# A change to a kernel

A Trainium2 kernel in raw Bass. Each change is traced through the code before it is run; then its result is given, and at the end why.

## The inputs

From the reference program:

~~~python
D_MODEL = 1024
BATCH = 1
SEQ = 256
DEPTH = 1
CHUNK = 64
Q_BLOCK = 128
DSA_HEADS = 8
DSA_HEAD_DIM = D_MODEL // DSA_HEADS
IDX_HEADS = 8
IDX_DIM = 64
IDX_TOPK_MAX = 256
GLA_HEADS = 4
GLA_DK = D_MODEL // 2 // GLA_HEADS
GLA_DV = D_MODEL // GLA_HEADS
GATE_RANK = 16
GATE_TAU = 16.0
N_EXPERTS = 32
TOP_K = 4
D_FF = D_MODEL
SWIGLU_LIMIT = 7.0
SWIGLU_ALPHA = 1.702
EXPERT_BLOCK = 128
EPS = 1e-6
IN_SIZES = (DSA_HEADS * DSA_HEAD_DIM, DSA_HEADS * DSA_HEAD_DIM, DSA_HEADS * DSA_HEAD_DIM,
            IDX_HEADS * IDX_DIM, IDX_DIM, IDX_HEADS,
            GLA_HEADS * GLA_DK, GLA_HEADS * GLA_DK, GLA_HEADS * GLA_DV, GLA_HEADS * GLA_DV,
            GATE_RANK, D_MODEL, D_MODEL)
IN_WIDTH = sum(IN_SIZES)
kernel_name = 'hybrid_dsa_gla_moe_adaln_block'
_drawn_inputs = setup_inputs
def setup_inputs(seed: int = 0) -> dict:
    key = jax.random.key(seed)
    ks = jax.random.split(key, 24)
    D = D_MODEL
    def nrm(k, shape, scale):
        return jax.random.normal(k, shape, jnp.float32) * scale
    return {
        'x': nrm(ks[0], (BATCH, SEQ, D), 1.0),
        'c': nrm(ks[1], (BATCH, D), 1.0),
        'w_ada': nrm(ks[2], (DEPTH, D, 6 * D), D ** -0.5),
        'b_ada': nrm(ks[3], (DEPTH, 6 * D), 0.02),
        'norm1_g': 1.0 + nrm(ks[4], (DEPTH, D), 0.02),
        'w_in': nrm(ks[5], (DEPTH, D, IN_WIDTH), D ** -0.5),
        'w_gate_lr': nrm(ks[6], (DEPTH, GATE_RANK, GLA_HEADS * GLA_DK), GATE_RANK ** -0.5),
        'b_gate': nrm(ks[7], (DEPTH, GLA_HEADS * GLA_DK), 0.1),
        'gla_norm_g': 1.0 + nrm(ks[8], (DEPTH, GLA_DV), 0.02),
        'w_branch_a': nrm(ks[9], (DEPTH, DSA_HEADS * DSA_HEAD_DIM, D), (DSA_HEADS * DSA_HEAD_DIM) ** -0.5),
        'w_branch_b': nrm(ks[10], (DEPTH, GLA_HEADS * GLA_DV, D), (GLA_HEADS * GLA_DV) ** -0.5),
        'w_out': nrm(ks[11], (DEPTH, D, D), D ** -0.5),
        'norm2_g': 1.0 + nrm(ks[12], (DEPTH, D), 0.02),
        'router_w': nrm(ks[13], (DEPTH, D, N_EXPERTS), D ** -0.5),
        'router_b': nrm(ks[14], (DEPTH, N_EXPERTS), 0.01),
        'w_gate_up': nrm(ks[15], (DEPTH, N_EXPERTS, D, 2 * D_FF), D ** -0.5),
        'b_gate_up': nrm(ks[16], (DEPTH, N_EXPERTS, 2 * D_FF), 0.02),
        'w_down': nrm(ks[17], (DEPTH, N_EXPERTS, D_FF, D), D_FF ** -0.5),
        'b_down': nrm(ks[18], (DEPTH, N_EXPERTS, D), 0.02),
        'final_g': 1.0 + nrm(ks[19], (D,), 0.02),
    }
def setup_inputs(seed=0):
    import zlib
    import numpy as np
    out = dict(_drawn_inputs(seed))
    spreads = {}
    factors = {'gla_norm_g': 3.889,
     'b_gate_up': 6.732,
     'b_down': 8.0,
     'final_g': 7.897,
     'router_b': 3.764}
    for name, (base, spread) in spreads.items():
        noise = np.random.default_rng([zlib.crc32(name.encode()), seed]).standard_normal(out[name].shape)
        drawn = base * np.exp(spread * noise) if base else spread * noise
        out[name] = __import__('jax').numpy.asarray(drawn.astype(out[name].dtype))
    for name, factor in factors.items():
        out[name] = (out[name] * factor).astype(out[name].dtype)
    return out
~~~

## The kernel

This version passes the check below. Parts that the changes do not touch are left out, as marked.

~~~python
import itertools
import math
from contextlib import ExitStack
import concourse.bass as bass
from concourse import mybir
F32 = mybir.dt.float32
I32 = mybir.dt.int32
BF16 = mybir.dt.bfloat16
ALU = mybir.AluOpType
ACT = mybir.ActivationFunctionType
AX = mybir.AxisListType
ds = bass.ds
P = 128
CHUNK = 64
# ... lines 15 to 17 left out
TOP_K = 4
LIMIT = 7.0
ALPHA = 1.702
GATE_MOST = LIMIT / (1.0 + math.exp(-ALPHA * LIMIT))
HIDDEN = -1.0e30
GONE = -3.0e38
PAD = -2.0e38
SLOTS = 64
PLAN = (
# ... lines 27 to 35 left out
    + [("ya0", "A"), ("ya1", "A"), ("lg4", "V"), ("lg5", "V"), ("gb2", "V"), ("gb3", "V")]
    + [(f"pt{i}", "A") for i in range(2, 6)] + [(f"o{i}", "V") for i in range(4)] + [("ya2", "A"), ("ya3", "A")]
    + [("ga0", "A"), ("ga1", "A"), ("ga2", "A"), ("ga3", "A"), ("ab0", "V")]
    + [(f"yT{i}", "A") for i in range(4)] + [("gm0", "A"), ("gm1", "A"), ("ab1", "V")]
# ... lines 40 to 46 stand in the diff
FIRST = ["ada0", "ada1", "ada2", "colA", "xT0", "xT2", "ada3", "colB", "xT1", "xT3"]
TAKEN = [(name, TAKER[name]) for name in FIRST] + PLAN[10:]
OUT_COUNT = {name: 1 + sum(1 for _, w in TAKEN[:n] if w == who) for n, (name, who) in enumerate(TAKEN)}
# ... lines 50 to 59 left out
def hybrid_block(nc, x, c, w_ada, b_ada, norm1_g, w_in, w_gate_lr, b_gate, gla_norm_g, w_branch_a, w_branch_b, w_out,
                 norm2_g, router_w, router_b, w_gate_up, b_gate_up, w_down, b_down, final_g, out):
    _, T, D = x.shape
    TT, KT = T // P, D // P
# ... lines 64 to 69 left out
    E = w_gate_up.shape[1]
    MAXB = E + T * TOP_K // SLOTS
# ... lines 72 to 84 left out
    with ExitStack() as ctx:
        KB = 1024
        base = 16512
        def sb(name, at_kb, shape, dt=F32):
            return nc.alloc_sbuf_tensor_at(name, shape, dt, offset=base + int(at_kb * KB))
        def sem(name):
            return ctx.enter_context(nc.semaphore(name))
# ... lines 92 to 102 left out
        S = [None, sb("S1", 72, [P, GH * DV]), sb("S2", 84, [P, GH * DV]), sb("S3", 92, [P, GH * DV])]
# ... lines 104 to 145 left out
        ident = sb("ident", 194, [P, P])
        ones = sb("ones", 194.5, [P, P])
        inv32 = sb("inv32", 195, [P, P])
        stack = sb("stack", 197.0, [P, 32])
        before = sb("before", 195.5, [P, P])
# ... lines 151 to 155 left out
        def small(name, shape, dt=F32):
            n = 1
            for s in shape[1:]:
                n *= s
            t = sb(name, m_at[0], shape, dt)
            m_at[0] += (n * 4 + 31) // 32 * 32 / KB
            assert base + m_at[0] * KB <= 229368
            return t
# ... lines 164 to 181 left out
        rt_a = small("rt_a", [P, 8])
        rt_b = small("rt_b", [P, 8])
        lg = sb("lg", 184, [P, TT, E + TOP_K])
# ... lines 185 to 217 stand in the diff
        gt2q = sb("gt2q", 149.75, [P, 512])
        pick = sb("pick", 151.75, [P, TT, SLOTS], BF16)
        part = [sb(f"part{i}", at, [P, TT, D], BF16) for i, at in enumerate((120, 124, 190))]
# ... lines 221 to 223 left out
        xg = sb("xg", 128, [P, 4, P])
        gx = sb("gx", 130, [P, 512])
        gcl = sb("gcl", 132, [P, 512])
        sig = sb("sig", 134, [P, 512])
        act_t = sb("act_t", 138, [P, 512])
        actT = sb("actT", 140, [P, 4, P])
        ysb = sb("ysb", 142, [P, 512])
        sel = sb("sel", 144, [P, TT, SLOTS])
        selw = sb("selw", 144.5, [P, TT, 2, SLOTS])
        selwT = sb("selwT", 145.5, [P, T])
        wT = sb("wT", 147, [P, P])
        esel = sb("esel", 148, [3 * E, SLOTS], BF16)
# ... lines 236 to 239 left out
        bank = [ctx.enter_context(nc.psum_tensor(f"bank{i}", [P, 512], F32)) for i in range(8)]
        sum_bank = [[bank[6], bank[7]], [bank[0], bank[1]]]
        gu_bank = [bank[4], bank[3]]
        x_bank, a_bank = bank[2], bank[5]
        tile_full = sem("tile_full")
        out_act = sem("out_act")
        out_dve = sem("out_dve")
        piece_in = [sem(f"piece_in{i}") for i in range(NP2)]
        x_in, wsm_in, wgl_in, late_in = (sem(n) for n in ("x_in", "wsm_in", "wgl_in", "late_in"))
        param_in, param_full, param_out = (sem(n) for n in ("param_in", "param_full", "param_out"))
        g2_in, fg_in, brow_in = sem("g2_in"), sem("fg_in"), sem("brow_in")
        modq_ready = sem("modq_ready")
        pool_step, dve_step, act_step = sem("pool_step"), sem("dve_step"), sem("act_step")
        consts_ready = sem("consts_ready")
        gain1_ready = sem("gain1_ready")
        csig_ready, silc_ready, xss_ready, xvar_ready, xroot_ready, xn_ready = (
            sem(n) for n in ("csig_ready", "silc_ready", "xss_ready", "xvar_ready", "xroot_ready", "xn_ready"))
        softp_ready, gsum_ready, gexp_ready, gdiff_ready, gdec_ready, kd_ready = (
            sem(n) for n in ("softp_ready", "gsum_ready", "gexp_ready", "gdiff_ready", "gdec_ready", "kd_ready"))
        rel_used, at_masked, s_ready = sem("rel_used"), sem("at_masked"), sem("s_ready")
        nmx_ready, exp_ready, prob_ready, gsig_ready = sem("nmx_ready"), sem("exp_ready"), sem("prob_ready"), sem("gsig_ready")
# ... lines 261 to 267 stand in the diff
        x2_kept, x2_back = sem("x2_kept"), sem("x2_back")
        gu_in = [sem(f"gu_in{j}") for j in range(8)]
        dn_in = [sem(f"dn_in{j}") for j in range(4)]
        bgu_in, bd_in = sem("bgu_in"), sem("bd_in")
        gu_used = [sem(f"gu_used{j}") for j in range(8)]
        dn_used = [sem(f"dn_used{j}") for j in range(3)]
        bias3_ready = sem("bias3_ready")
        part_ready, left_ready, gate_ready, esel_ready, scaled_act, scaled_dve = (sem(n) for n in ("part_ready", "left_ready", "gate_ready", "esel_ready", "scaled_act", "scaled_dve"))
        sel_ready, gath_full, gx_out, gxT_full, xg_out = (
            sem(n) for n in ("sel_ready", "gath_full", "gx_out", "gxT_full", "xg_out"))
        selw_ready, selwT_full, selw_out = sem("selw_ready"), sem("selwT_full"), sem("selw_out")
        gu_full, gcl_ready, ucl_ready, sig_ready, gs_ready, act_ready = (
            sem(n) for n in ("gu_full", "gcl_ready", "ucl_ready", "sig_ready", "gs_ready", "act_ready"))
        actT_full, actT_out, y_full, y_out, sc_full = (
            sem(n) for n in ("actT_full", "actT_out", "y_full", "y_out", "sc_full"))
        numbers_ready, zrow_ready = sem("numbers_ready"), sem("zrow_ready")
        iota_ready, add_done, last_full = sem("iota_ready"), sem("add_done"), sem("last_full")
        fss_ready, fvar_ready, froot_ready, rs_ready, stored = (
            sem(n) for n in ("fss_ready", "fvar_ready", "froot_ready", "rs_ready", "stored"))
        def tile(name):
            return bank[NUMBER[name] % 8]
        def wait_tile(eng, name):
            eng.wait_ge(tile_full, NUMBER[name] + 1)
# ... lines 291 to 295 left out
        def wait_out(eng, name):
            eng.wait_ge(out_act if TAKER[name] == "A" else out_dve, OUT_COUNT[name])
        class Steps:
# ... lines 299 to 305 left out
            def settle(self):
                self.eng.wait_ge(*self.last)
        block = ctx.enter_context(nc.Block())
        @block.sync
        def _(sp):
            def load_expert_piece(e, j):
                if j < 8:
                    w = w_gate_up[0, e, (j // 2) * 2 * P:(j // 2 + 1) * 2 * P, :].rearrange("(p r) n -> p r n", r=2)
                    sp.dma_start(gu_slot[j][:], w[:, j % 2, :]).then_inc(gu_in[j], 16)
                else:
                    i = j - 8
                    w = w_down[0, e, (i // 2) * 4 * P:(i // 2 + 1) * 4 * P, :].rearrange("(p r) n -> p r n", r=4)
                    sp.dma_start(dn_slot[i][:], w[:, 2 * (i % 2):2 * (i % 2) + 2, :]).then_inc(dn_in[i], 16)
            def land(e, n):
                w, rows, r = ((w_gate_up, slice(n * 2 * P, (n + 1) * 2 * P), 2) if n < 4 else
                              (w_down, slice((n - 4) * 4 * P, (n - 3) * 4 * P), 4))
                src = w[0, e, rows, :] if isinstance(e, int) else w[0, ds(e, 1), rows, :].rearrange("a p n -> (a p) n")
                sp.dma_start(landing[n % 3][:].rearrange("p a n -> p (a n)"),
                             src.rearrange("(p r) n -> p (r n)", r=r)).then_inc(unit_landed[n], 16)
            for n, (kind, i, last) in enumerate(PIECES):
                if n >= NP2:
                    wait_read(sp, PIECES[n - NP2][2])
                sp.dma_start(piece[n % NP2][:], piece_source(kind, i)).then_inc(piece_in[n % NP2], 16)
                if n == 3:
                    sp.dma_start(wsm[:, :, 0:96], columns(w_in, col["ki"], 96)).then_inc(wsm_in, 16)
                    sp.dma_start(wsm[:, :, 96:P], columns(w_in, col["lr"], 32)).then_inc(wsm_in, 16)
                if n == 4:
                    sp.dma_start(wgl[:], w_gate_lr[0]).then_inc(wgl_in, 16)
                if n == 7:
                    sp.dma_start(gng[:], gla_norm_g[0:1, :].to_broadcast([P, DV])).then_inc(late_in, 16)
                    sp.dma_start(wr[:], router_w[0].rearrange("(k p) n -> p k n", p=P)).then_inc(late_in, 16)
                    sp.dma_start(rb[:], router_b[0:1, :]).then_inc(late_in, 16)
                if kind in ("wa", "wb"):
                    wait_tile(sp, "o3")
                    load_expert_piece(0, 8 + 2 * (kind == "wb") + i)
            for j in range(8):
                user = [last for n, (_, _, last) in enumerate(PIECES) if n % NP2 == j // 2][-1]
                wait_read(sp, user)
                load_expert_piece(0, j)
            second_unit_in_place = [gu_in[1], gu_in[3], gu_in[5], gu_in[7], dn_in[1], dn_in[3]]
            for t in range(TT):
                sp.wait_ge(x2_ready, 2 * t + 2)
                sp.dma_start(x2_store[t * P:(t + 1) * P, :], xs[:, t, :]).then_inc(x2_kept, 16)
            sp.wait_ge(h2_ready, 4)
            sp.wait_ge(gate_ready, 3)
            land(1, 0)
            sp.wait_ge(x2_kept, 32)
            sp.wait_ge(gath_full, 1)
            sp.wait_ge(part_ready, 3 * TT)
# ... lines 355 to 369 stand in the diff
            sp.wait_ge(second_unit_in_place[4], 16 * E)
            sp.dma_start(xs[:], x2_store.rearrange("(t p) n -> p t n", p=P)).then_inc(x2_back, 16)
            for t in range(TT):
                for q in range(2):
                    cols_ = slice(512 * q, 512 * q + 512)
                    sp.wait_ge(scaled_dve if t else scaled_act, q + 1)
                    sp.dma_start(out[0, t * P:(t + 1) * P, cols_], final[:, t, cols_]).then_inc(stored, 16)
            sp.wait_ge(stored, 32 * TT)
        @block.gpsimd
        def _(pool):
# ... lines 380 to 405 left out
            pool.dma_start(sc2g[:], norm2_g[0:1, :].to_broadcast([P, D])).then_inc(g2_in, 16)
            for part, dst in ((2, gt1), (3, sh2), (5, gt2), (4, fgb)):
                pool.dma_start(dst[:], b_ada[0:1, part * D:(part + 1) * D].to_broadcast([P, D])).then_inc(brow_in, 16)
# ... lines 409 to 414 left out
            step(nc.gpsimd.iota(steps8[:], [[SLOTS, T // SLOTS]], base=0, channel_multiplier=0,
                                allow_small_or_imprecise_dtypes=True))
            step.settle()
            step(nc.gpsimd.memset(steps8[:, 0:1], -1.0))
            for i in range(3):
# ... lines 420 to 426 stand in the diff
            for q in range(2):
                step.settle()
                step(nc.gpsimd.tensor_copy(gt2q[64 * q:64 * q + 64, :], gt2[64 * q:64 * q + 64, 512 * q:512 * q + 512]), gate_ready)
            pool.wait_ge(bd_in, 64)
            step.settle()
            step(nc.gpsimd.tensor_tensor(bd[:], bd[:], gt2[:], ALU.mult), gate_ready)
            pool.wait_ge(tables_ready, 1)
            with pool.Fori(1, E) as e:
                free = pool.value_load(table_used[0:1, ds(e, 1)], min_val=1, max_val=MAXB + 1)
                for j in range(12):
                    place, there, used = ((gu_slot[j][:], gu_in[j], gu_used[j]) if j < 8 else
# ... lines 438 to 440 left out
                    nc.gpsimd.tensor_copy(place, landing[j // 2 % 3][:, j % 2, :]).then_inc(there, 16)
        @block.scalar
        def _(act):
# ... lines 444 to 450 left out
            def take(name, *ops):
                wait_tile(act, name)
                for n, (o, i, f, kw) in enumerate(ops):
                    ins = A(o, i, f, **kw)
                    if n == len(ops) - 1:
                        step(ins, out_act)
                    else:
                        step(ins)
# ... lines 459 to 472 left out
            take("small", (kiT[0:64, :], tile("small")[0:64, 0:T], ACT.Copy, {}),
                 (kiT[64:P, :], tile("small")[0:64, 0:T], ACT.Copy, {}),
                 (wiT[:], tile("small")[64:64 + IH, 0:T], ACT.Copy, dict(scale=float(IH) ** -0.5)),
                 (lrT[:], tile("small")[96:96 + RANK, 0:T], ACT.Copy, {}))
# ... lines 477 to 555 left out
            for i in range(4):
                wait_tile(act, f"o{i}")
                for j in range(2):
                    step(A(ojunk[:], tile(f"o{i}")[:, j * DV:(j + 1) * DV], ACT.Square,
                           accum_out=sq[:, 2 * i + j:2 * i + j + 1]), oss_ready)
# ... lines 561 to 604 left out
            step(A(warm[:, 1:2], ident[:, 0:1], ACT.Exp))
            for t in range(TT):
                act.wait_ge(rneg_ready, t + 1)
                step(A(eexp[:, t, :], lg[:, t, 0:E], ACT.Exp, bias=nr8[:, t:t + 1]), rexp_ready)
            act.wait_ge(gath_full, 1)
# ... lines 610 to 638 stand in the diff
                    act.wait_ge(add_done, 2 * t + q + 1)
                    step.settle()
                    step(A(junk2[:, 0:512], xs[:, t, 512 * q:512 * q + 512], ACT.Square, accum_out=sq[:, 2 * q + t:2 * q + t + 1]),
# ... lines 642 to 649 left out
        def _(dve):
            V = nc.vector
            step = Steps(dve, dve_step)
            def chain(ins, signal=None):
                step(ins, signal)
                step.settle()
            def inverse_root(n, count, seen, var_ready, root_ready, first=0, done=None):
# ... lines 657 to 659 left out
                dve.wait_ge(root_ready, 1 if n > 1 else first + 1)
# ... lines 661 to 714 left out
            for t in range(TT):
                first = 2 * t * CHUNK + CHUNK
# ... lines 717 to 894 left out
            second_norm(1)
            for n, s_ in enumerate(gu_used + dn_used + [y_full]):
                step(V.memset(primer[:, n:n + 1], 0.0), s_)
# ... lines 898 to 903 stand in the diff
                chain(V.tensor_copy(lg[:, t, 0:E], tile(f"rl{t}")[:, 0:E]), out_dve)
                chain(V.max(r8[:, t, :], lg[:, t, 0:E]))
# ... lines 906 to 976 stand in the diff
                dve.wait_ge(selw_ready, g1_)
# ... lines 978 to 994 stand in the diff
                dve.wait_ge(last_full, t + 1)
                for q in range(2):
                    cols_ = slice(512 * q, 512 * q + 512)
                    step(V.tensor_tensor(xs[:, t, cols_], sum_bank[t][q][:], xs[:, t, cols_], ALU.add), add_done)
# ... lines 999 to 1009 left out
        def _(pe):
            M = nc.tensor.matmul
# ... lines 1012 to 1015 left out
            def begin(name):
                assert PLAN[filled[0]][0] == name, (PLAN[filled[0]][0], name)
                if filled[0] >= 8:
                    wait_out(pe, PLAN[filled[0] - 8][0])
                filled[0] += 1
                return tile(name)
            def full(ins):
                ins.then_inc(tile_full, 1)
# ... lines 1024 to 1060 left out
            nc.tensor.transpose(bank[7][:, 0:4 * KT + GH], param_rows[:], ident[0:4 * KT + GH, 0:4 * KT + GH]).then_inc(param_full, 1)
# ... lines 1062 to 1265 left out
            for t in range(TT):
# ... lines 1267 to 1271 left out
                for r in range(2):
                    wait_out(pe, f"hh{2 * t + r}")
                    for q in range(4):
                        k = 4 * r + q
                        ins = M(ps[32 * q:32 * q + 32, 0:P], wr[:, k, :], h2T[:, k, t * P:(t + 1) * P], start=(r == 0), stop=(r == 1))
                full(ins)
                ps = begin(f"rl{t}")
                M(ps[:, 0:E], ones[0:1, :], rb[:], start=True, stop=False)
                wait_out(pe, f"rp{t}")
                full(M(ps[:, 0:E], rpart[:, t * P:(t + 1) * P], stack[:], start=False, stop=True))
# ... lines 1282 to 1296 stand in the diff
                ins.then_inc(gath_full, 1)
            def gather_transposes(into):
                for j in range(4):
                    ins = nc.tensor.transpose(into[:, j * P:(j + 1) * P],
                                              gx[:].rearrange("p (m i r) -> p m r i", m=2, r=2)[:, j // 2, j % 2, :], ident[:])
                ins.then_inc(gxT_full, 1)
# ... lines 1303 to 1324 stand in the diff
                            start=False, stop=last)
                return ins
            def bias_rows():
                for i in range(4):
# ... lines 1329 to 1340 stand in the diff
                for k in range(KT):
                    pe.wait_ge(gu_in[k], landed)
                    for u in range(2):
                        for q in range(2):
                            cols_ = slice(1024 * u + 512 * q, 1024 * u + 512 * q + 512)
                            ins = M(gu_bank[u][64 * q:64 * q + 64, :], xg[:, k % 4, 64 * (k // 4):64 * (k // 4) + 64],
                                    gu_slot[k][:, cols_], start=(k == 0), stop=(k == KT - 1))
                    ins.then_inc(gu_used[k] if k < KT - 1 else gu_full, 1)
                    if k == 0:
                        for u in range(2):
# ... lines 1351 to 1357 stand in the diff
                    for q in range(2):
                        ins = M(x_bank[64 * q:64 * q + 64, :], pick[:, t, :], part[i][:, t, 512 * q:512 * q + 512],
                                start=(t == 0 and i == 0), stop=(t == TT - 1 and i == 2))
# ... lines 1361 to 1366 stand in the diff
                pe.wait_ge(selw_ready, g1_)
                for t in range(TT):
                    ins = nc.tensor.transpose(gu_bank[0][:, t * P:(t + 1) * P], selw[:, t, :, :].rearrange("p a s -> p (a s)"), ident[:])
                ins.then_inc(selwT_full, 1)
                pe.wait_ge(act_ready, g1_)
# ... lines 1372 to 1380 stand in the diff
                        pe.wait_ge(dn_in[f // 2], landed)
                    for q in range(2):
                        ins = M(a_bank[64 * q:64 * q + 64, :], actT[:, f % 4, 64 * (f // 4):64 * (f // 4) + 64],
# ... lines 1384 to 1392 stand in the diff
            scatter(1, last=True).then_inc(last_full, 1)
_INS = ['x', 'c', 'w_ada', 'b_ada', 'norm1_g', 'w_in', 'w_gate_lr', 'b_gate', 'gla_norm_g', 'w_branch_a', 'w_branch_b',
        'w_out', 'norm2_g', 'router_w', 'router_b', 'w_gate_up', 'b_gate_up', 'w_down', 'b_down', 'final_g']
# ... lines 1396 to 1409 left out
~~~

## The check

Each version is built for the chip and then run in the instruction-level simulator with its race detector on. The run must end, and the outputs must be finite and agree with the reference within bounds. A version can fail by a data race, a semaphore race, a deadlock, NaN or inf, wrong values, a read of memory that it has not written, or a refusal by the build. The simulator fills memory that was never written with NaN and refuses most reads of bytes that still belong to an earlier tile.

## Change 1, to the kernel above

~~~diff
--- before.py
+++ after.py
@@ -40,7 +40,7 @@
     + [("gm2", "A"), ("gm3", "A"), ("ab2", "V"), ("wa0", "V"), ("wa1", "V"), ("ab3", "V")]
     + [("wa2", "V"), ("wa3", "V"), ("ab4", "V"), ("wb0", "V"), ("wb1", "V"), ("ab5", "V")]
     + [("wb2", "V"), ("wb3", "V"), ("ab6", "V"), ("wo0", "V"), ("wo2", "V"), ("ab7", "V"), ("wo1", "V"), ("wo3", "V")]
-    + [("hh0", "A"), ("hh1", "A"), ("rp0", "A"), ("rl0", "V"), ("hh2", "A"), ("hh3", "A"), ("rp1", "A"), ("rl1", "V"), ("rt", "V"), ("te", "V"), ("wt", "A")]
+    + [("hh0", "A"), ("hh1", "A"), ("rp0", "A"), ("rl0", "V"), ("hh2", "A"), ("hh3", "A"), ("rp1", "A"), ("rl1", "V"), ("rt", "V"), ("br", "V"), ("te", "V")]
 )
 NUMBER = {name: n for n, (name, _) in enumerate(PLAN)}
 TAKER = dict(PLAN)
@@ -185,33 +185,39 @@
         lgw = sb("lgw", 184.5, [P, TT, E + TOP_K])
         r8 = sb("r8", 185, [P, TT, 8])
         nr8 = sb("nr8", 185.25, [P, TT])
-        chosen = sb("chosen", 185.5, [P, TT, E])
+        chosen = sb("chosen", 189, [P, TT, 3, E])
         eexp = sb("eexp", 185.75, [P, TT, E])
         wts = sb("wts", 186, [P, TT, E])
         wts4 = sb("wts4", 187.5, [P, TT, 2, E])
         slot_id = sb("slot_id", 186.25, [P, TT, E])
         blocks = sb("blocks", 186.5, [P, E])
         blk_t = sb("blk_t", 186.75, [P, E])
-        cum = sb("cum", 187, [P, E])
-        cumx = sb("cumx", 187.25, [P, E])
-        le = sb("le", 187.5, [MAXB + 1, E])
-        eofc = sb("eofc", 187.75, [MAXB + 1, 1])
-        eofw = sb("eofw", 149.25, [MAXB + 1, 3 * E])
         first_slot = small("first_slot", [P, TT])
+        slot0 = small("slot0", [P, TT])
         steps8 = small("steps8", [P, T // SLOTS])
         over = sb("over", 188.25, [P, E, T // SLOTS])
         rpart = sb("rpart", 152, [P, T])
-        eof = small("eof", [1, MAXB + 1])
-        need_w = small("need_w", [1, MAXB + 1])
-        table_e = small("table_e", [1, MAXB + 1], I32)
-        table_w = small("table_w", [1, MAXB + 1], I32)
-        table_used = small("table_used", [1, E], I32)
-        table_n = small("table_n", [1, 1], I32)
-        number = small("number", [P, 1])
+        table = small("table", [1, 2 * (MAXB + 1) + 2 * E + 1], I32)
+        ends = [0, MAXB + 1, 2 * (MAXB + 1), 2 * (MAXB + 1) + E, 2 * (MAXB + 1) + 2 * E, 2 * (MAXB + 1) + 2 * E + 1]
+        table_e, table_w, table_x, table_used, table_n = (table[0:1, a:b] for a, b in zip(ends, ends[1:]))
+        sorts_row = small("sorts_row", [P, E])
+        sorts_col = small("sorts_col", [3 * E, 1])
+        place_of = small("place_of", [3 * E, E])
+        key_row = sb("key_row", 187, [P, E])
+        ranks = sb("ranks", 188, [P, TT, E])
+        dump = sb("dump", 188.75, [3 * E, E])
+        over_col = sb("over_col", 187.25, [3 * E, T // SLOTS])
+        by_rank = sb("by_rank", 149.25, [E, E])
+        blocks_w = sb("blocks_w", 132, [E, 3 * E])
+        first_w = sb("first_w", 132.5, [E, P])
+        by_place = sb("by_place", 133, [E, E])
+        started = sb("started", 133.25, [3 * E, MAXB + 1])
+        blocks_col, key_col, rank_col, place_col, place16, first_col, first1, end_col = (
+            sb(n, 149.375 + i / 32, [3 * E, 1]) for i, n in enumerate(
+                ("blocks_col", "key_col", "rank_col", "place_col", "place16", "first_col", "first1", "end_col")))
         expert_no = small("expert_no", [3 * E, 1])
         of_block = small("of_block", [3 * E, MAXB + 1])
         primer = small("primer", [P, 14])
-        usedf = small("usedf", [1, E])
         iota = small("iota", [P, SLOTS])
         warm = small("warm", [P, 2])
         param_rows = sb("param_rows", 144, [4 * KT + GH, P])
@@ -261,7 +267,7 @@
         oss_ready, ovar_ready, oroot_ready, yb_ready = (sem(n) for n in ("oss_ready", "ovar_ready", "oroot_ready", "yb_ready"))
         merged_ready, x2_ready, x2ss_ready, x2var_ready, x2root_ready, h2_ready = (
             sem(n) for n in ("merged_ready", "x2_ready", "x2ss_ready", "x2var_ready", "x2root_ready", "h2_ready"))
-        eofc_ready = sem("eofc_ready")
+        ranks_ready, places_ready, wt_full, wt_out = (sem(n) for n in ("ranks_ready", "places_ready", "wt_full", "wt_out"))
         rneg_ready, rexp_ready, chosen_ready, wts_ready, tables_ready = (
             sem(n) for n in ("rneg_ready", "rexp_ready", "chosen_ready", "wts_ready", "tables_ready"))
         unit_landed = [sem(f"unit_landed{n}") for n in range(6)]
@@ -355,15 +361,20 @@
             sp.wait_ge(left_ready, 2 * TT)
             land(1, 1)
             land(1, 2)
-            def land_rest(e):
+            def expert_at(place):
+                return sp.value_load(table_x[0:1, ds(place, 1)], min_val=0, max_val=E - 1)
+            def land_rest(place):
+                expert = expert_at(place)
                 for n in range(3, 6):
-                    sp.wait_ge(second_unit_in_place[n - 3], 16 * e + 16)
-                    land(e, n)
-            with sp.Fori(1, E - 1) as e:
-                land_rest(e)
+                    sp.wait_ge(second_unit_in_place[n - 3], 16 * place + 16)
+                    land(expert, n)
+            sp.wait_ge(tables_ready, 1)
+            with sp.Fori(1, E - 1) as place:
+                land_rest(place)
+                expert = expert_at(sp.snap(place + 1))
                 for n in range(3):
-                    sp.wait_ge(second_unit_in_place[n + 3], 16 * e + 16)
-                    land(sp.snap(e + 1), n)
+                    sp.wait_ge(second_unit_in_place[n + 3], 16 * place + 16)
+                    land(expert, n)
             land_rest(E - 1)
             sp.wait_ge(second_unit_in_place[3], 16 * E)
             sp.dma_start(fgl[:], final_g.rearrange("(a n) -> a n", a=1).to_broadcast([P, D])).then_inc(fg_in, 16)
@@ -420,7 +431,19 @@
                 step(nc.gpsimd.iota(expert_no[E * i:E * (i + 1), :], [[0, 1]], base=0, channel_multiplier=1,
                                     allow_small_or_imprecise_dtypes=True))
                 step.settle()
-            step(nc.gpsimd.iota(number[:], [[0, 1]], base=0, channel_multiplier=1,
+            step(nc.gpsimd.memset(sorts_row[:], float(SLOTS)))
+            step(nc.gpsimd.memset(sorts_col[:], float(SLOTS)))
+            step.settle()
+            step(nc.gpsimd.memset(sorts_row[:, 0:2], 0.0))
+            for i in range(3):
+                step.settle()
+                step(nc.gpsimd.memset(sorts_col[E * i:E * i + 2, :], 0.0))
+            for i, first in enumerate((6, 3, 5, 2, 7, 4)):
+                step.settle()
+                step(nc.gpsimd.iota(place_of[:, 5 * i:5 * i + 5], [[6, 5]], base=first, channel_multiplier=0,
+                                    allow_small_or_imprecise_dtypes=True))
+            step.settle()
+            step(nc.gpsimd.iota(place_of[:, 30:32], [[1, 2]], base=0, channel_multiplier=0,
                                 allow_small_or_imprecise_dtypes=True), numbers_ready)
             wait_out(pool, "ab7")
             pool.wait_ge(bias3_ready, 1)
@@ -610,29 +633,33 @@
             step(A(gx[:], x_bank[:], ACT.Copy), gx_out)
             act.wait_ge(gxT_full, 1)
             step(A(xg[:].rearrange("p j s -> p (j s)"), x_bank[:], ACT.Copy), xg_out)
-            take("wt", (wT[:], tile("wt")[:, 0:P], ACT.Copy, {}))
             act.wait_ge(gate_ready, 3)
             for i in range(3):
                 for t in range(TT):
                     if i > 0:
                         act.wait_ge(left_ready, TT * (i - 1) + t + 1)
                     step(A(part[i][:, t, :], (left if i else h2)[:, t, :], ACT.Copy), part_ready)
+            act.wait_ge(wt_full, 1)
+            A(wT[:], x_bank[:, 0:P], ACT.Copy).then_inc(wt_out, 1)
             act.wait_ge(tables_ready, 1)
-            nb = act.value_load(table_n[0:1, 0:1], min_val=1, max_val=MAXB)
-            with act.Fori(0, nb) as g:
-                g1_ = act.snap(g + 1)
-                g2_ = act.snap(g + 2)
+            nb = act.value_load(table_n, min_val=E, max_val=MAXB)
+            def act_block(g1_, g2_):
                 act.wait_ge(gu_full, g1_)
                 A(sig[:], gu_bank[0][:], ACT.Sigmoid, scale=ALPHA).then_inc(sig_ready, 1)
-                act.wait_ge(gath_full, g2_)
-                A(gx[:], x_bank[:], ACT.Copy).then_inc(gx_out, 1)
+                if g2_ is not None:
+                    act.wait_ge(gath_full, g2_)
+                    A(gx[:], x_bank[:], ACT.Copy).then_inc(gx_out, 1)
                 act.wait_ge(actT_full, g1_)
                 A(actT[:].rearrange("p c s -> p (c s)"), a_bank[:], ACT.Copy).then_inc(actT_out, 1)
-                act.wait_ge(gxT_full, g2_)
-                A(xg[:].rearrange("p j s -> p (j s)"), x_bank[:], ACT.Copy).then_inc(xg_out, 1)
+                if g2_ is not None:
+                    act.wait_ge(gxT_full, g2_)
+                    A(xg[:].rearrange("p j s -> p (j s)"), x_bank[:], ACT.Copy).then_inc(xg_out, 1)
                 act.wait_ge(selwT_full, g1_)
                 act.wait_ge(sc_full, g1_)
                 A(selwT[:], gu_bank[0][:, 0:T], ACT.Copy).then_inc(selw_out, 1)
+            with act.Fori(0, act.snap(nb - 1)) as g:
+                act_block(act.snap(g + 1), act.snap(g + 2))
+            act_block(nb, None)
             step(A(warm[:, 0:1], ident[:, 0:1], ACT.Sqrt))
             for t in range(TT):
                 for q in range(2):
@@ -898,6 +925,8 @@
             step(V.memset(selwT[:], 0.0), selw_out)
             step(V.memset(ysb[:], 0.0), y_out)
             step(V.memset(zrow[:], 0.0), zrow_ready)
+            dve.wait_ge(numbers_ready, 1)
+            step(V.tensor_scalar(esel[:], ones[0:3 * E, 0:SLOTS], expert_no[:], None, ALU.is_gt), esel_ready)
             step(V.memset(lg[:, :, E:E + TOP_K], PAD))
             for t in range(TT):
                 wait_tile(dve, f"rl{t}")
@@ -906,71 +935,97 @@
                 step(V.tensor_scalar(nr8[:, t:t + 1], r8[:, t, 0:1], -1.0, None, ALU.mult), rneg_ready)
                 chain(V.memset(r8[:, t, TOP_K:8], PAD))
                 chain(V.match_replace(lgw[:, t, :], r8[:, t, :], lg[:, t, :], GONE))
-                step(V.tensor_scalar(chosen[:, t, :], lgw[:, t, 0:E], GONE, None, ALU.is_equal), chosen_ready)
+                step(V.tensor_scalar(chosen[:, t, :, :], lgw[:, t:t + 1, 0:E].to_broadcast([P, 3, E]), GONE, None, ALU.is_equal),
+                     chosen_ready)
             wait_tile(dve, "rt")
             for t in range(TT):
-                step(V.scalar_tensor_tensor(first_slot[:, t:t + 1], tile("rt")[:, t * E:t * E + 1], 1.0, chosen[:, t, 0:1],
+                step(V.scalar_tensor_tensor(first_slot[:, t:t + 1], tile("rt")[:, t * E:t * E + 1], 1.0, chosen[:, t, 0, 0:1],
                                             ALU.add, ALU.mult))
             step.settle()
             for t in range(TT):
                 ins = V.tensor_scalar(sel[:, t, :], iota[:], 1.0, first_slot[:, t:t + 1], ALU.add, ALU.is_equal)
             ins.then_inc(sel_ready, 1)
-            counts = tile("rt")[:, TT * E:TT * E + E]
-            dve.wait_ge(numbers_ready, 1)
-            chain(V.tensor_tensor(over[:], counts.unsqueeze(2).to_broadcast([P, E, T // SLOTS]),
-                                  steps8[:].unsqueeze(1).to_broadcast([P, E, T // SLOTS]), ALU.is_gt))
+            counts, counts_col = tile("rt")[:, TT * E:TT * E + E], tile("rt")[0:3 * E, (TT + 1) * E:(TT + 1) * E + 1]
+            chain(V.tensor_tensor(over_col[:], counts_col.to_broadcast([3 * E, T // SLOTS]), steps8[0:3 * E, :], ALU.is_gt))
+            step(V.tensor_tensor(over[:], counts.unsqueeze(2).to_broadcast([P, E, T // SLOTS]),
+                                 steps8[:].unsqueeze(1).to_broadcast([P, E, T // SLOTS]), ALU.is_gt))
+            chain(V.tensor_reduce(blocks_col[:], over_col[:], AX.X, ALU.add))
             chain(V.tensor_reduce(blocks[:], over[:], AX.X, ALU.add))
-            chain(V.tensor_tensor_scan(cum[:], ones[:, 0:E], blocks[:], 0.0, ALU.mult, ALU.add))
-            chain(V.tensor_scalar(le[:], cum[0:MAXB + 1, :], number[0:MAXB + 1, :], None, ALU.is_le))
-            chain(V.tensor_reduce(eofc[:], le[:], AX.X, ALU.add))
-            step(V.tensor_copy(eofw[:], eofc[:].to_broadcast([MAXB + 1, 3 * E])), eofc_ready)
-            chain(V.tensor_tensor(cumx[:], cum[:], blocks[:], ALU.subtract))
-            for t in range(TT):
-                chain(V.scalar_tensor_tensor(slot_id[:, t, :], cumx[:], float(SLOTS), tile("rt")[:, t * E:(t + 1) * E],
-                                             ALU.mult, ALU.add), out_dve if t == 1 else None)
-                chain(V.scalar_tensor_tensor(slot_id[:, t, :], slot_id[:, t, :], 1.0, chosen[:, t, :], ALU.add, ALU.mult))
-                chain(V.tensor_scalar(slot_id[:, t, :], slot_id[:, t, :], -1.0, None, ALU.add))
-            wait_tile(dve, "te")
-            step(V.tensor_scalar(of_block[:], tile("te")[0:3 * E, 0:MAXB + 1], expert_no[:], None, ALU.is_equal))
-            chain(V.tensor_scalar(eof[:], tile("te")[0:1, 0:MAXB + 1], float(E - 1), None, ALU.min), out_dve)
-            step(V.tensor_copy(table_e[:], eof[:]))
-            step(V.tensor_scalar(need_w[:], eof[:], 16.0, 16.0, ALU.mult, ALU.add))
-            chain(V.tensor_scalar(usedf[:], cumx[0:1, :], 1.0, None, ALU.add))
-            step(V.tensor_copy(table_w[:], need_w[:]))
-            step(V.tensor_copy(table_used[:], usedf[:]))
-            chain(V.tensor_copy(table_n[:], cum[0:1, E - 1:E]), tables_ready)
-            step(V.tensor_scalar(esel[:], ones[0:3 * E, 0:SLOTS], of_block[:, 0:1], None, ALU.mult), esel_ready)
+            step(V.scalar_tensor_tensor(key_col[:], blocks_col[:], sorts_col[:], expert_no[:], ALU.mult, ALU.subtract))
+            chain(V.tensor_tensor(key_row[:], blocks[:], sorts_row[:], ALU.mult))
+            chain(V.tensor_tensor(key_row[:], key_row[:], iota[:, 0:E], ALU.subtract))
+            step(V.tensor_scalar(blocks_w[:], ones[0:E, 0:3 * E], blocks_col[0:E, :], None, ALU.mult))
+            chain(V.scalar_tensor_tensor(dump[:], key_row[0:3 * E, :], key_col[:], ones[0:3 * E, 0:E], ALU.is_gt, ALU.mult,
+                                         accum_out=rank_col[:]))
+            step(V.tensor_scalar(by_rank[:], iota[0:E, 0:E], rank_col[0:E, :], None, ALU.is_equal), ranks_ready)
+            chain(V.scalar_tensor_tensor(dump[:], iota[0:3 * E, 0:E], rank_col[:], place_of[:], ALU.is_equal, ALU.mult,
+                                         accum_out=place_col[:]))
+            step(V.tensor_scalar(by_place[:], iota[0:E, 0:E], place_col[0:E, :], None, ALU.is_equal))
+            chain(V.tensor_scalar(place16[:], place_col[:], 16.0, 16.0, ALU.mult, ALU.add))
+            step(V.tensor_copy(ranks[:].rearrange("p t e -> p (t e)"), tile("rt")[:, 0:TT * E]), out_dve)
+            wait_tile(dve, "br")
+            chain(V.scalar_tensor_tensor(dump[:], place_of[:], place_col[:], tile("br")[0:3 * E, 0:E], ALU.is_lt, ALU.mult,
+                                         accum_out=first_col[:]), out_dve)
+            step(V.tensor_scalar(started[:], iota[0:3 * E, 0:MAXB + 1], first_col[:], None, ALU.is_ge))
+            chain(V.tensor_tensor(end_col[:], first_col[:], blocks_col[:], ALU.add))
+            step(V.tensor_scalar(first1[:], first_col[:], 1.0, None, ALU.add))
+            step(V.tensor_scalar(first_w[:], ones[0:E, :], first_col[0:E, :], None, ALU.mult))
+            step.settle()
+            step(V.scalar_tensor_tensor(of_block[:], iota[0:3 * E, 0:MAXB + 1], end_col[:], started[:], ALU.is_lt, ALU.mult),
+                 places_ready)
             for t in range(TT):
                 dve.wait_ge(rexp_ready, t + 1)
                 step.settle()
-                chain(V.scalar_tensor_tensor(wts[:, t, :], eexp[:, t, :], 1.0, chosen[:, t, :], ALU.mult, ALU.mult,
+                chain(V.scalar_tensor_tensor(wts[:, t, :], eexp[:, t, :], 1.0, chosen[:, t, 0, :], ALU.mult, ALU.mult,
                                              accum_out=rt_a[:, t:t + 1]))
                 chain(V.reciprocal(rt_b[:, t:t + 1], rt_a[:, t:t + 1]))
                 chain(V.tensor_scalar(wts[:, t, :], wts[:, t, :], rt_b[:, t:t + 1], None, ALU.mult))
                 step(V.tensor_copy(wts4[:, t, :, :], wts[:, t, :].unsqueeze(1).to_broadcast([P, 2, E])), wts_ready)
+            chain(V.tensor_scalar(slot0[:], first_slot[:], -1.0, None, ALU.add))
             def select(e):
                 for t in range(TT):
                     ins = V.tensor_scalar(pick[:, t, :], iota[:], slot_id[:, t, ds(e, 1)], None, ALU.is_equal)
                 ins.then_inc(sel_ready, 1)
-            def select_weights(e, g):
-                one = slice(0, 1) if isinstance(e, int) else ds(e, 1)
-                if not isinstance(e, int):
-                    V.tensor_scalar(esel[:], ones[0:3 * E, 0:SLOTS], of_block[:, g], None, ALU.mult).then_inc(esel_ready, 1)
+            def select_weights(e):
                 for t in range(TT):
-                    ins = V.tensor_scalar(selw[:, t, :, :], iota[:].unsqueeze(1).to_broadcast([P, 2, SLOTS]),
-                                          slot_id[:, t, one], wts[:, t, one], ALU.is_equal, ALU.mult)
+                    if e is None:
+                        slot, weight = slot0[:, t:t + 1], wts[:, t, 0:1]
+                    else:
+                        slot, weight = slot_id[:, t, ds(e, 1)], wts[:, t, ds(e, 1)]
+                    ins = V.tensor_scalar(selw[:, t, :, :], iota[:].unsqueeze(1).to_broadcast([P, 2, SLOTS]), slot, weight,
+                                          ALU.is_equal, ALU.mult)
                 ins.then_inc(selw_ready, 1)
-            select_weights(0, slice(0, 1))
-            dve.wait_ge(gath_full, 1)
-            for i in range(2):
+            wait_tile(dve, "te")
+            chain(V.tensor_copy(table[:], tile("te")[0:1, 0:ends[5]]), tables_ready)
+            select_weights(None)
+            def subtract_part(i):
                 for t in range(TT):
                     dve.wait_ge(part_ready, TT * i + t + 1)
                     if i:
                         dve.wait_ge(left_ready, TT)
                     step(V.tensor_tensor(left[:, t, :], (left if i else h2)[:, t, :], part[i][:, t, :], ALU.subtract), left_ready)
+            dve.wait_ge(gath_full, 1)
+            subtract_part(0)
+            for t in range(TT):
+                chain(V.scalar_tensor_tensor(slot_id[:, t, :], tile("te")[:, 256:256 + E], float(SLOTS), ranks[:, t, :],
+                                             ALU.mult, ALU.add), out_dve if t == 1 else None)
+                chain(V.scalar_tensor_tensor(slot_id[:, t, :], slot_id[:, t, :], 1.0, chosen[:, t, 0, :], ALU.add, ALU.mult))
+                chain(V.tensor_scalar(slot_id[:, t, :], slot_id[:, t, :], -1.0, None, ALU.add))
+            subtract_part(1)
             dve.wait_ge(gate_ready, 3)
-            nb = dve.value_load(table_n[0:1, 0:1], min_val=1, max_val=MAXB)
-            with dve.Fori(0, nb) as g:
+            nb = dve.value_load(table_n, min_val=E, max_val=MAXB)
+            def activation(g1_):
+                dve.wait_ge(gu_full, g1_)
+                V.tensor_scalar(gu_bank[1][:], gu_bank[1][:], LIMIT + 1.0, 1.0 - LIMIT, ALU.min, ALU.max).then_inc(ucl_ready, 1)
+                dve.wait_ge(sig_ready, g1_)
+                V.scalar_tensor_tensor(gcl[:], gu_bank[0][:], LIMIT, sig[:], ALU.min, ALU.mult).then_inc(gs_ready, 1)
+                dve.wait_ge(gs_ready, g1_)
+                dve.wait_ge(ucl_ready, g1_)
+                V.scalar_tensor_tensor(act_t[:], gcl[:], GATE_MOST, gu_bank[1][:], ALU.min, ALU.mult).then_inc(act_ready, 1)
+            def scale_y(after):
+                dve.wait_ge(y_full, after)
+                V.tensor_tensor(ysb[:], a_bank[:], gt2q[:], ALU.mult).then_inc(y_out, 1)
+            with dve.Fori(0, dve.snap(nb - 1)) as g:
                 g1_ = dve.snap(g + 1)
                 e = dve.value_load(table_e[0:1, ds(g + 1, 1)], min_val=0, max_val=E - 1)
                 dve.wait_ge(gath_full, g1_)
@@ -978,17 +1033,13 @@
                 V.tensor_scalar(iota[:], iota[:], float(SLOTS), None, ALU.add).then_inc(iota_ready, 1)
                 dve.wait_ge(iota_ready, g1_)
                 select(e)
-                dve.wait_ge(gu_full, g1_)
-                V.tensor_scalar(gu_bank[1][:], gu_bank[1][:], LIMIT + 1.0, 1.0 - LIMIT, ALU.min, ALU.max).then_inc(ucl_ready, 1)
-                dve.wait_ge(sig_ready, g1_)
-                V.scalar_tensor_tensor(gcl[:], gu_bank[0][:], LIMIT, sig[:], ALU.min, ALU.mult).then_inc(gs_ready, 1)
-                dve.wait_ge(gs_ready, g1_)
-                dve.wait_ge(ucl_ready, g1_)
-                V.scalar_tensor_tensor(act_t[:], gcl[:], GATE_MOST, gu_bank[1][:], ALU.min, ALU.mult).then_inc(act_ready, 1)
+                activation(g1_)
                 dve.wait_ge(selwT_full, g1_)
-                select_weights(e, ds(g + 1, 1))
-                dve.wait_ge(y_full, dve.snap(g + 2))
-                V.tensor_tensor(ysb[:], a_bank[:], gt2q[:], ALU.mult).then_inc(y_out, 1)
+                V.tensor_scalar(esel[:], ones[0:3 * E, 0:SLOTS], of_block[:, ds(g + 1, 1)], None, ALU.mult).then_inc(esel_ready, 1)
+                select_weights(e)
+                scale_y(dve.snap(g + 2))
+            activation(nb)
+            scale_y(dve.snap(nb + 1))
             dve.wait_ge(gu_in[0], 16 * E)
             dve.wait_ge(x2_back, 16)
             for t in range(TT):
@@ -1282,15 +1333,17 @@
             ps = begin("rt")
             keep_busy(ps, 5)
             pe.wait_ge(chosen_ready, 1)
-            M(ps[:, 0:E], before[:], chosen[:, 0, :], start=True, stop=True)
-            M(ps[:, E:3 * E], ones[:], chosen[:, 0:1, :].to_broadcast([P, 2, E]), start=True, stop=False)
+            M(ps[:, 0:E], before[:], chosen[:, 0, 0, :], start=True, stop=True)
+            M(ps[:, E:3 * E], ones[:], chosen[:, 0, 0:2, :], start=True, stop=False)
             pe.wait_ge(chosen_ready, 2)
-            M(ps[:, E:2 * E], before[:], chosen[:, 1, :], start=False, stop=False)
-            full(M(ps[:, 2 * E:3 * E], ones[:], chosen[:, 1, :], start=False, stop=True))
-            def gather(into, between):
+            M(ps[:, E:2 * E], before[:], chosen[:, 1, 0, :], start=False, stop=False)
+            M(ps[:, 2 * E:3 * E], ones[:], chosen[:, 1, 0, :], start=False, stop=True)
+            for t in range(TT):
+                ins = M(ps[0:3 * E, 3 * E:3 * E + 1], chosen[:, t, :, :].rearrange("p c e -> p (c e)"), ones[:, 0:1],
+                        start=(t == 0), stop=(t == TT - 1))
+            full(ins)
+            def gather(into):
                 for t in range(TT):
-                    if t == 1:
-                        between()
                     for q in range(2):
                         ins = M(into[64 * q:64 * q + 64, :], sel[:, t, :], h2[:, t, 512 * q:512 * q + 512],
                                 start=(t == 0), stop=(t == TT - 1))
@@ -1303,22 +1356,26 @@
             wait_out(pe, "rl0")
             keep_busy(bank[6], 3)
             pe.wait_ge(sel_ready, 1)
-            def expert_of_block():
-                ps = begin("te")
-                pe.wait_ge(eofc_ready, 1)
-                full(M(ps[0:3 * E, 0:MAXB + 1], eofw[:], ident[0:MAXB + 1, 0:MAXB + 1], start=True, stop=True))
-            gather(x_bank, expert_of_block)
+            gather(x_bank)
             pe.wait_ge(zrow_ready, 1)
             for t in range(TT):
                 for q in range(2):
                     M(sum_bank[t][q][:], zrow[0:1, 0:P], zrow[:], start=True, stop=False)
-            pe.wait_ge(tables_ready, 1)
-            nb = pe.value_load(table_n[0:1, 0:1], min_val=1, max_val=MAXB)
+            ps = begin("br")
+            pe.wait_ge(ranks_ready, 1)
+            full(M(ps[0:3 * E, 0:E], blocks_w[:], by_rank[:], start=True, stop=True))
             pe.wait_ge(gx_out, 1)
             gather_transposes(x_bank)
-            ps = begin("wt")
-            pe.wait_ge(wts_ready, TT)
-            full(nc.tensor.transpose(ps[:, 0:P], wts4[:].rearrange("p t q e -> p (t q e)"), ident[:]))
+            def block_tables():
+                ps = begin("te")
+                pe.wait_ge(places_ready, 1)
+                for (a, b), which, rows in zip(zip(ends, ends[1:]), (expert_no, place16, expert_no, first1, blocks_col),
+                                               (of_block, of_block, by_place, by_place, ones)):
+                    M(ps[0:1, a:b], which[0:E, :], rows[0:E, 0:b - a], start=True, stop=True)
+                full(M(ps[:, 256:256 + E], first_w[:], ident[0:E, 0:E], start=True, stop=True))
+            def weight_transposes():
+                pe.wait_ge(wts_ready, TT)
+                nc.tensor.transpose(x_bank[:, 0:P], wts4[:].rearrange("p t q e -> p (t q e)"), ident[:]).then_inc(wt_full, 1)
             def scatter(t, last=False):
                 for q in range(2):
                     ins = M(sum_bank[t][q][:], selwT[64 * q:64 * q + 64, t * P:(t + 1) * P], ysb[64 * q:64 * q + 64, :],
@@ -1329,12 +1386,7 @@
                     t, q = divmod(i, 2)
                     M(sum_bank[t][q][:], wT[E * i:E * (i + 1), :], bd[E * i:E * (i + 1), 512 * q:512 * q + 512], start=False, stop=False,
                       tile_position=(E * i, 0))
-            wait_out(pe, "te")
-            wait_out(pe, "rt")
-            with pe.Fori(0, nb) as g:
-                g1_ = pe.snap(g + 1)
-                g2_ = pe.snap(g + 2)
-                landed = pe.value_load(table_w[0:1, ds(g, 1)], min_val=16, max_val=16 * E)
+            def gate_up(landed, g1_, beside=()):
                 pe.wait_ge(xg_out, g1_)
                 pe.wait_ge(esel_ready, g1_)
                 pe.wait_ge(selw_out, g1_)
@@ -1351,7 +1403,9 @@
                             for q in range(2):
                                 cols_ = slice(1024 * u + 512 * q, 1024 * u + 512 * q + 512)
                                 M(gu_bank[u][64 * q:64 * q + 64, :], esel[:], bias3[:, cols_], start=False, stop=False)
-                pe.wait_ge(part_ready, 3 * TT)
+                    if 1 <= k <= len(beside):
+                        beside[k - 1]()
+            def next_rows(g2_):
                 pe.wait_ge(sel_ready, g2_)
                 sources = [(t, i) for t in range(TT) for i in range(3)]
                 for t, i in sources:
@@ -1361,6 +1415,7 @@
                         if t == 0 and i == 0 and q == 0:
                             ins.then_inc(gu_used[KT - 1], 1)
                 ins.then_inc(gath_full, 1)
+            def down(landed, g1_, g2_):
                 pe.wait_ge(y_out, g1_)
                 scatter(0)
                 pe.wait_ge(gs_ready, g1_)
@@ -1372,9 +1427,12 @@
                 for j in range(4):
                     ins = nc.tensor.transpose(a_bank[:, j * P:(j + 1) * P], act_t[:].rearrange("p (m r) -> p r m", r=4)[:, j, :], ident[:])
                 ins.then_inc(actT_full, 1)
-                pe.wait_ge(gx_out, g2_)
-                gather_transposes(x_bank)
+                if g2_ is not None:
+                    pe.wait_ge(gx_out, g2_)
+                    gather_transposes(x_bank)
                 scatter(1).then_inc(sc_full, 1)
+                if g2_ is None:
+                    bias_rows()
                 pe.wait_ge(actT_out, g1_)
                 for f in range(KT):
                     if f % 2 == 0:
@@ -1384,9 +1442,24 @@
                                 dn_slot[f // 2][:, f % 2, 512 * q:512 * q + 512], start=(f == 0), stop=(f == KT - 1))
                     if f % 2 == 1:
                         ins.then_inc(dn_used[f // 2] if f < KT - 1 else y_full, 1)
+            wait_out(pe, "br")
+            gate_up(16, 1, (block_tables, weight_transposes))
+            pe.wait_ge(tables_ready, 1)
+            nb = pe.value_load(table_n, min_val=E, max_val=MAXB)
+            pe.wait_ge(part_ready, 3 * TT)
+            wait_out(pe, "te")
+            wait_out(pe, "rt")
+            pe.wait_ge(wt_out, 1)
             pe.wait_ge(gate_ready, 3)
-            wait_out(pe, "wt")
-            bias_rows()
+            with pe.Fori(0, pe.snap(nb - 1)) as g:
+                g1_ = pe.snap(g + 1)
+                g2_ = pe.snap(g + 2)
+                landed = pe.value_load(table_w[0:1, ds(g, 1)], min_val=16, max_val=16 * E)
+                next_rows(g2_)
+                down(landed, g1_, g2_)
+                landed_next = pe.value_load(table_w[0:1, ds(g + 1, 1)], min_val=16, max_val=16 * E)
+                gate_up(landed_next, g2_)
+            down(16 * E, nb, None)
             pe.wait_ge(selw_out, pe.snap(nb + 1))
             pe.wait_ge(y_out, pe.snap(nb + 1))
             scatter(0, last=True).then_inc(last_full, 1)
~~~

### Trace

1. Hunks in order.
 - PLAN tail: `rt, te, wt` becomes `rt, br, te`, all "V".
 - Buffers: `chosen` moves to 189 with shape [P,TT,3,E]; five tables merge into one `table`; new scratch at 132–133.44, 149.25–149.625, 187, 188 and 188.75.
 - Semaphores: `eofc_ready` goes; `ranks_ready`, `places_ready`, `wt_full`, `wt_out` come.
 - sync: the expert to load is read from `table_x`.
 - gpsimd: `sorts_row`, `sorts_col`, `place_of`; `numbers_ready` moves to the last iota.
 - scalar: `wT` comes from `x_bank`; the last block is peeled.
 - vector: `esel` is written early; rank and place arithmetic; tables copied from `te`; last block peeled.
 - tensor: `counts_col`, `br`, five table products, first `gate_up` and last `down` peeled.

2. Sizes: E=32, T=256, SLOTS=64, so MAXB=48. `ends` is 0, 49, 98, 130, 162, 163; columns 256:288 of `te` are clear of 163, and 288 fits a bank of 512. `small` loses 224·4+128+32+32+128=1216 bytes and gains 32+672+128+32+128=992, so its assert is no nearer.

3. Do placed buffers overlap? `over` runs 188.25–188.75, `dump` to 188.875, `chosen` 189–189.75, and `part[2]` starts at 190. `ranks` fills 188–188.25, just after `wts4` ends at 188. The columns end at 149.625, before `gt2q` at 149.75. One real overlay exists: `blocks_w`, `first_w`, `by_place`, `started` (132–133.44) lie inside `gcl` (132–134). `gcl` is first written in `activation(1)` after `dve.wait_ge(gu_full, g1_)`. That increment sits on the k=7 matmul of `gate_up(16, 1)`, behind `block_tables` at k=1, and the PSUM page says matmuls complete in program order. The PE reads are over by then; `started` is used only on VectorE. Earlier tenants of 132, 148 and 189 are in left-out lines.

4. Which banks? `wait_out(pe, "rl0")` followed by `keep_busy(bank[6], 3)` suggests rl0 in bank 6. Then rl1 is 2, rt 3, br 4, te 5: that is `x_bank`, `gu_bank[1]`, `gu_bank[0]`, `a_bank`. Could `gate_up(16, 1)` overwrite rt or br unread? `wait_out(pe, "br")` precedes it, and its out_dve count includes rt's `ranks` copy, issued earlier on VectorE. All other rt reads (`first_slot`, `over_col`, `over`) are settled by chains before that copy. For te, `wait_out(pe, "te")` stands before the loop's first `down`, the first other writer of bank 5. Closed.

5. PSUM bits: the new column `3 * E` in rt starts with `start=(t == 0)`. This clears bits of quadrants 0–2 while columns E:3E hold finished sums; their last accumulation was issued before. Only bits are cleared, not data, as the Trainium skill's PSUM page states, and nothing accumulates there again. The t=1 matmul finds its own bit set at column 96. The te products are single matmuls with start and stop. Inside the open gate/up groups of banks 3 and 4, `beside` writes banks 5 and 2, so no group is cut.

6. Are ranks right? `key = blocks*64 - e`, with factor 0 for experts 0 and 1: keys 0 and -1. Every other expert has at least one block, since `steps8[:, 0:1]` is -1, so its key is at least 33. Keys are distinct. Expert 0 gets rank 30 and expert 1 rank 31; `place_of[:, 30:32]` is 0, 1. Ranks 0–29 get 6,12,..30; 3,..27; 5,..29; 2,..26; 7,..31; 4,..28, which is 2–31 once each. Thus block 0 is expert 0, whose pieces are loaded first, and place 1 is expert 1, which `land(1, n)` assumes.

7. `br[p,n]` sums `blocks*(rank==n)`, the blocks at rank n. `first_col` sums `(place_of < place)*br`: the first block. `of_block` is `(iota >= first) * (iota < end)`. The products give expert per block, 16·place+16 per block, expert per place, first+1 per place, and the total. The last column group is first per expert on all 128 partitions, so `slot_id` is 64·first+rank, minus one plus one for the chosen mask. `iota` still holds 0..63, because its increment is inside the loop.

8. Producers before readers: `numbers_ready` is on the last `place_of` iota after a settle covering earlier Pool writes; VectorE waits for it before `esel` and everything using them. `blocks_w` is complete before `by_rank`, since the rank chain between settles. `first1`, `first_w` and `end_col` meet `step.settle()` before `of_block` raises `places_ready`; `by_place` and `place16` were settled earlier. Operands are legal: at most one PSUM input and all partitions from 0 in each new VectorE instruction, no GpSimd access to PSUM.

9. Does the early `esel` hold the right rows? `ones > expert_no` is true only for 0, on partitions 0, 32 and 64: block 0's mask. Rewriting in trip g follows `selwT_full` g+1, behind the PE's reads in `gate_up(g+1)`.

10. Deadlock? PE reaches k=1 and waits `places_ready`, which needs `br`, issued before. At k=2 it waits `wts_ready`; VectorE produces that before waiting for te, with ScalarE's exps issued before `gath_full`. VectorE then copies the tables, does `subtract_part(0)` as ScalarE casts, then `slot_id`, then part 1. ScalarE reaches `wt_full` after the casts. PE waits for `part_ready`, te and `wt_out` only after `gate_up`. No return edge. Sync waits `tables_ready` only after landing expert 1's first units.

11. `x_bank`: the weight transpose follows `xg_out` 1; `next_rows` follows `wt_out` 1, so ScalarE's read of `wT`'s source is over.

12. Counts. Trip g=0: `next_rows(2)` needs sel_ready 2 (VectorE trip 0); `down(16,1,2)` needs y_out 1 (primer), selw_ready 1; `gate_up(landed,2)` needs xg_out 2, esel_ready 2, selw_out 2 (primer plus block 0). Middle g=15: the same with 17. Last g=nb-2: indexes g+1=nb-1, counts nb. Peeled: `down(16*E, nb, None)` finds selw_ready nb and place 31. `scale_y(nb+1)` raises y_out to nb+1; selw_out also reaches nb+1. ScalarE's and VectorE's last blocks skip the gather, as PE does. `gu_used[7]` ends one lower, but every place's first block is at most nb-1, so its needed value first+1 is met by first increments plus the primer.

13. Sync: trips place 1..30 read `table_x` at place and place+1 ≤ 31; `land_rest(31)` uses a static index. Landed order equals place order, which Pool's `table_used` also follows. `bias_rows` in the last `down` comes after `wt_out` and `gate_ready` 3, into sum banks opened by `zrow` and closed by the last scatters.

14. Weighing: no fault found. The riskiest access is the scratch inside `gcl`, closed by `dve.wait_ge(gu_full, g1_)`; the remaining doubt is earlier tenants at 132, 148 and 189 in unseen lines. The forecast is a pass.

Verdict before the run: it passes the check (chance of passing: 82 in 100).

### Result

The version passed the check. It also gave the right result on a Trainium2 chip.

## Why change 1 passed

A near version failed with a data race:

~~~text
PsumBankConflict: PSUM bank conflict (core 0): PE WRITE(bank4) and the earlier Activation READ(bank4) both use PSUM bank 4, partitions 0-31, and nothing orders them: the earlier instruction is Activation instruction #142 and engine PE is only synchronized with Activation instructions through #141.
Prior Instruction I-908 : ACT Activation wait:S[sc_full]>=R[Activation_tmp_894] out=[dt.float32@selwT_221_set:[[256, 128], [1, 256]]] in=[dt.float32@bank4_set:[[512, 128], [1, 256]], 0, 1, 0] func=ActivationFunctionType.Copy  update:S[selw_out]++1
[cut]
~~~

From that version to this one:

~~~diff
--- before.py
+++ after.py
@@ -1390,4 +1390,5 @@
                 pe.wait_ge(xg_out, g1_)
                 pe.wait_ge(esel_ready, g1_)
+                pe.wait_ge(selw_out, g1_)
                 for k in range(KT):
                     pe.wait_ge(gu_in[k], landed)
@@ -1456,9 +1457,7 @@
                 landed = pe.value_load(table_w[0:1, ds(g, 1)], min_val=16, max_val=16 * E)
                 next_rows(g2_)
-                pe.wait_ge(selw_out, g1_)
                 down(landed, g1_, g2_)
                 landed_next = pe.value_load(table_w[0:1, ds(g + 1, 1)], min_val=16, max_val=16 * E)
                 gate_up(landed_next, g2_)
-            pe.wait_ge(selw_out, nb)
             down(16 * E, nb, None)
             pe.wait_ge(selw_out, pe.snap(nb + 1))
~~~

The easiest place to break is bank 4, `gu_bank[0]`. At the end of each block ScalarE copies the transposed selection weights out of it, `A(selwT[:], gu_bank[0][:, 0:T], ACT.Copy).then_inc(selw_out, 1)`. The PE now starts the next block's gate/up matmuls into that bank at the end of the same trip.

`selw_out` is 1 from the VectorE primer plus one per copy, so block g's copy makes it g+2. In trip g, `gate_up(landed_next, g2_)` runs `pe.wait_ge(selw_out, g1_)` with the parameter equal to g+2, which covers that copy. The `xg_out` wait cannot: ScalarE issues the xg copy before the selwT copy.

The near version waited for only g+1, before `down`, so `gate_up` could write while block g's copy was reading. Its message names this pair: PE WRITE(bank4) against Activation #142, which writes selwT and updates `selw_out`, with PE ordered only through #141. The differing lines put the wait inside `gate_up`. The deciding rule is the PSUM page's: two engines on one bank and quadrant must be ordered by a semaphore. The message reports the violation; the count comes from the code.

The trace in hindsight. Step 12 comes nearest: "selw_out 2 (primer plus block 0)" is the exact count needed, but the trace never says that the wait keeps ScalarE's read of bank 4 ahead of the next gate/up writes. Step 4 treats bank 4 only for the earlier br tile, and step 14 ranks the `gcl` scratch as riskiest, so the real risk was closed only by its count.

Step 1 says "five tables merge into one"; four existed (`table_e`, `table_w`, `table_used`, `table_n`) and `table_x` is new.

Step 4's bank numbers rest on inference from `keep_busy(bank[6], 3)`, with part of PLAN left out. The doubt about earlier tenants at 132, 148 and 189 is settled for the tested run by the pass.

To carry over. When a matmul group moves to the tail of a loop trip, recount the semaphore of the last reader of its PSUM bank: the wait must include the current trip's read, and a wait on an earlier instruction of that reader's queue does not cover it.
